# A change to a kernel

A Trainium2 kernel in raw Bass. Each change is traced through the code before it is run; then its result is given, and at the end why.

## The inputs

From the reference program:

~~~python
D_MODEL = 1024
BATCH = 1
SEQ = 512
DEPTH = 1
GRID_W = 64
CTX_LEN = 256
N_FOURIER_GROUPS = 4
FOURIER_GROUP_W = 128
FOURIER_W = N_FOURIER_GROUPS * FOURIER_GROUP_W
N_HEADS = 8
QK_NOPE = 64
QK_ROPE = 32
HEAD_QK = QK_NOPE + QK_ROPE
V_DIM = 64
Q_LORA = 256
KV_LORA = 128
MLA_W = N_HEADS * V_DIM
N_BRANCH = 2
D_FF = 4 * D_MODEL
D_IN = FOURIER_W + Q_LORA + KV_LORA + QK_ROPE + N_BRANCH * D_MODEL
ROPE_THETA = 10000.0
Q_BLOCK = 128
EPS = 1e-6
D_MIX = D_MODEL
D_CONV = D_MIX // 2
D_MLSTM = D_MIX - D_CONV
N_HEADS_2 = 4
HEAD_DIM = D_MLSTM // N_HEADS_2
CONV_WIDTH = 31
QK_CONV_WIDTH = 4
CHUNK = 128
N_GROUPS = 4
EXPERTS_PER_GROUP = 8
N_EXPERTS = N_GROUPS * EXPERTS_PER_GROUP
TOP_K = 2
D_EXPERT = D_MODEL // 2
MOE_BLOCK = 256
F_BIAS_LO = 3.0
F_BIAS_HI = 6.0
D_IN_2 = 2 * D_CONV + 4 * D_MLSTM + 2 * N_HEADS_2
_drawn_inputs = setup_inputs
def setup_inputs(seed=0):
    out = dict(first_inputs(seed))
    for name, value in second_inputs(seed + 1).items():
        if name != "x":
            out[name + "_2"] = value
    return out
def setup_inputs(seed=0):
    import zlib
    import numpy as np
    out = dict(_drawn_inputs(seed))
    spreads = {}
    factors = {'ctx': 3.928,
     'norm1_g': 4.459,
     'b_gate': 8.0,
     'q_norm_g': 8.0,
     'kv_norm_g': 8.0,
     'q_gain': 8.0,
     'k_gain': 8.0,
     'conv_b_2': 3.221,
     'conv_ln_g_2': 4.904,
     'conv_ln_b_2': 4.77,
     'qk_conv_b_2': 5.825,
     'mlstm_norm_g_2': 3.062,
     'norm_ffn_g_2': 2.908,
     'router_group_b_2': 8.0,
     'router_expert_b_2': 5.622,
     'final_norm_g_2': 2.806}
    for name, (base, spread) in spreads.items():
        noise = np.random.default_rng([zlib.crc32(name.encode()), seed]).standard_normal(out[name].shape)
        drawn = base * np.exp(spread * noise) if base else spread * noise
        out[name] = __import__('jax').numpy.asarray(drawn.astype(out[name].dtype))
    for name, factor in factors.items():
        out[name] = (out[name] * factor).astype(out[name].dtype)
    return out
~~~

## The kernel

This version passes the check below. Parts that the changes do not touch are left out, as marked.

~~~python
from contextlib import ExitStack
import concourse.bass as bass
from concourse import mybir
import numpy as np
F32 = mybir.dt.float32
FR = mybir.dt.float32r
BF = mybir.dt.bfloat16
I32 = mybir.dt.int32
U32 = mybir.dt.uint32
ALU = mybir.AluOpType
ACT = mybir.ActivationFunctionType
AX = mybir.AxisListType
# ... lines 13 to 76 left out
    at, n = {}, 0
    for name, w in VECTORS:
        at[name] = n
        n += w
    return at, n
def unit_table():
    units, at = [], {}
    def put(key, w, k0, k1, n0, n1):
        at.setdefault(key, []).append(len(units))
        units.append((w, k0, k1, n0, n1))
# ... lines 87 to 89 left out
    def wide(key, w, k0, k1, n0, n1, step=256):
# ... lines 91 to 134 left out
        assert self.real or key not in self.value, key
# ... lines 136 to 139 left out
    def done(self, *key):
        if key == (None,):
            return None, 0
        if not self.real:
            return None, 0
        name, n = self.value[key]
        return self.sem(name), n
# ... lines 147 to 160 left out
    def wait_ge(self, sem, value):
        if sem is not None and value > 0 and self.seen.get(id(sem), 0) < value:
            self.e.wait_ge(sem, value)
            self.seen[id(sem)] = value
class Bank:
    def __init__(self, i, t, before):
        self.i, self.t, self.before = i, t, before
class Banks:
# ... lines 169 to 171 left out
    def restart(self):
        self.at = {}
        self.freed, self.held, self.turn = [(None,)] * len(self.tiles), set(), 0
    def take(self, key, freed, hold=False):
# ... lines 176 to 179 left out
        assert key not in self.at, key
# ... lines 181 to 184 left out
        self.at[key] = b
# ... lines 186 to 194 left out
def build(nc, A, out, ctx):
    def sb(name, shape, dt=F32):
        return ctx.enter_context(nc.sbuf_tensor(name, shape, dt))
    book = Book(lambda name: ctx.enter_context(nc.semaphore(name)))
    done = book.done
# ... lines 200 to 203 left out
    def at(name, off, shape, dt=F32):
        made[name] = made.get(name, 0) + 1
        t = nc.alloc_sbuf_tensor_at(f"{name}{made[name]}", [P] + list(shape), dt, offset=base0 + 4 * off, align_bytes=4)
        return t[tuple(slice(None) for _ in range(len(shape) + 1))]
    O_HH, O_CST, O_SCR, O_RST, O_RAW, O_HL, PH = 4112, 12352, 13712, 14736, 15248, 21392, 33680
    ccols, cw = layout_constants()
    cst = at("cst", O_CST, [cw])
    def C(name):
        o, w = ccols[name]
        return cst[:, o:o + w]
    ident = C("ident")
    columns, width = vector_columns()
    vec = sb("vec", [P, width])
    modc = sb("modc", [P, 48, 2])
    mc = sb("mc", [P, 4, 2])
    sil = sb("sil", [P, 16])
    silh = sb("silh", [P, 4, 8], FR)
    rowbuf = sb("rowbuf", [4, 512])
    A1, A2 = sb("A1", [P, 8, 2]), sb("A2", [P, 8])
    oneD, oneQ = sb("oneD", [P, 4]), sb("oneQ", [P, 4])
    oneK, one1, one5 = sb("oneK", [P, 128]), sb("one1", [P, 128]), sb("one5", [P, 128])
    eps, warm = sb("eps", [P, 1]), sb("warm", [P, 1])
    z32 = sb("z32", [P, 32])
    rcol = sb("rcol", [P, 16])
    wifs = sb("wifs", [P, 8, 40], FR)
    wifH, wifL = wifs[:, :, 0:36], wifs[:, :, 4:40]
    z4, mp, dec, nml = sb("z4", [4, 128]), sb("mp", [4, 8]), sb("dec", [4, 4]), sb("nml", [4, 4])
    acol, wcol, dbc, ecol = (sb(n, [P, 4, 4]) for n in ("acol", "wcol", "dbc", "ecol"))
    rb = sb("rb", [P, 36])
    ovi = sb("ovi", [1, 16], I32)
    idt, gsl = sb("idt", [P, NBLK], U32), sb("gsl", [P, NBLK])
    keep = sb("keep", [P, 48])
    fs = sb("fs", [P, 8])
    sqs = sb("sqs", [P, 512])
    nst = sb("nst", [P, 4, 4])
    dmax, vsum = sb("dmax", [P, 16]), sb("vsum", [P, 16])
    scr = at("scr", O_SCR, [2, 512])
    rst = at("rst", O_RST, [512])
    mod_sum = {j: (sqs, rst)[j % 2] for j in range(4, 12)}
    xT = at("xT", 0, [DK, T])
    hH, hL = at("hH", O_HH, [DK, T], FR), at("hL", O_HH + 4096, [DK, T], FR)
    hd_ = nc.dram_tensor("h_scratch", [T, D], F32, kind="Internal").ap()
    od = nc.dram_tensor("sum_scratch", [T, D], F32, kind="Internal").ap()
    ps = Banks([ctx.enter_context(nc.psum_tensor(f"ps{i}", [P, 512], F32)) for i in range(8)])
    def col(name, i=0):
        return vec[:, columns[name] + i:columns[name] + i + 1]
    def cols(name, n):
        return vec[:, columns[name]:columns[name] + n]
    def bcol(i):
        return col("b_in_2", i)
    class Place:
        def __init__(self, off):
            self.off, self.loads, self.last = off, 0, None
    class Unit:
        pass
    raw_ring = [Place(O_RAW + 2048 * i) for i in range(3)]
    half_ring = [Place(O_HL + 4096 * i) for i in range(3)]
    units = []
    FIRST_RAW = {3: PH + 4096, 4: PH + 12192, 5: PH + 10144, 9: PH + 8192}
    FIRST_HALF = {8: (PH, PH + 2048), 9: (PH + 4096, PH + 15456)}
    def stream(view, k, n, split=True):
        u = Unit()
        u.n, u.view, u.split = len(units), view, split
        w = k * n
        if u.n in FIRST_RAW:
            r = Place(FIRST_RAW[u.n])
        else:
            r = raw_ring.pop(0)
            raw_ring.append(r)
        u.place = r.off
        u.flat = at("raw", r.off, [2048])[:, 0:w]
        u.raw = u.flat.rearrange("p (k n) -> p k n", k=k)
        u.raw_before, r.last = r.last, u
        u.blocks, u.half_keys = None, []
        if split:
            if u.n in FIRST_HALF:
                hi, lo = FIRST_HALF[u.n]
                h = Place(hi)
            else:
                h = half_ring.pop(0)
                half_ring.append(h)
                hi, lo = h.off, h.off + 2048
            u.half_off = hi
            u.hi = at("whi", hi, [w], FR).rearrange("p (k n) -> p k n", k=k)
            u.lo = at("wlo", lo, [w], FR).rearrange("p (k n) -> p k n", k=k)
            u.half_keys = [("pe", "use", h.last.n)] if h.last else []
            h.last = u
# ... lines 291 to 296 stand in the diff
    third = half_ring[2]
    WINOGRAD = {n: ch for ch in range(1, 4) for n in order["up", ch]}
    BEHIND = {n for ch in range(1, 4) for n in order["dn", ch]}
    for i, (name, k0, k1, n0, n1) in enumerate(table):
        if i == order["g"][0]:
            while half_ring[0].off != O_HL + 4096:
                half_ring.append(half_ring.pop(0))
        if i == order["wo"][0]:
            FIRST_RAW[i], FIRST_RAW[i + 1], FIRST_RAW[i + 2] = O_HH, O_HH + 2048, O_RST
            while half_ring[0].off != O_HL:
                half_ring.append(half_ring.pop(0))
        if i == order["cg"][0]:
            half_ring.remove(third)
        w = (k1 - k0) * (n1 - n0)
        if i in WINOGRAD:
            u = units[stream(A["streamed"][i, :, 0:w], k1 - k0, n1 - n0, False)]
            c = order["up", WINOGRAD[i]].index(i)
            if i == order["up", 1][0]:
                block_user.update({(h.off - O_HL) // 1024 + j: ("pe", "use", h.last.n) for h in half_ring for j in range(4)})
            first = (half_ring[0].off - O_HL) // 1024 + 7 * c
# ... lines 317 to 324 stand in the diff
            continue
# ... lines 326 to 332 stand in the diff
    U_G, U_WO, U_OUT = order["g"], order["wo"], order["out"]
    U_UP, U_DN = [order["up", ch] for ch in range(4)], [order["dn", ch] for ch in range(4)]
    STEPS = [(n, None, 4 * c + 3) for c, n in enumerate(U_DN[0])]
    STEP_AT = {n: 4 * c for c, n in enumerate(U_DN[0])}
    for ch in range(1, 4):
        for n in U_UP[ch] + U_DN[ch]:
            STEP_AT[n] = STEPS[-1][2] + 1
            STEPS += [(n, j, STEP_AT[n] + j) for j in range(7)] if n in WINOGRAD else [(n, None, STEP_AT[n] + 3)]
    U_QK, U_CG, U_CA, U_V, U_O, U_OUT2 = (order[n] for n in ("qk", "cg", "ca", "v", "o", "out2"))
    MODS = MOD_FIRST
    def expert_units(what, x):
        k, n = (2, 1024) if what == "d" else (4, 512)
        return [stream(A["experts"][x, 2 * "gud".index(what) + h], k, n) for h in range(2)]
    half_ring.append(Place(third.off))
    U_E = {("g", 0): expert_units("g", 0)}
    raw_ring.append(Place(PH + 6144))
    half_ring.append(Place(PH + 12288))
    U_E["u", 0] = expert_units("u", 0)
    for x in range(1, NEXP):
        if x == 2:
            raw_ring.append(Place(PH + 8192))
        U_E["g", x] = expert_units("g", x)
        if x == 1:
            raw_ring[0:0] = [Place(PH), Place(PH + 2048)]
        for what in "du" if x + 1 < NEXP else "ud":
            U_E[what, x - (what == "d")] = expert_units(what, x - (what == "d"))
    U_E["d", NEXP - 1] = expert_units("d", NEXP - 1)
    FIFTH = min(u.n for u in units if u.place == PH + 8192 and u.n > U_OUT2[3])
    AFTER = {U_KV: (("dve", "lo", 3),), U_E["u", 0][0]: (("pe", "den", 3), ("pe", "sum", 11, 3)), U_E["g", 1][1]: (("pe", "gN", 7),)}
    ctxT = at("ctxT", PH + 6144, [8, 256])
    hcH, hcL = at("hcH", PH + 8192, [8, 256], FR), at("hcL", PH + 10240, [8, 256], FR)
    y = at("y", PH, [8, 512])
    qraw, kvraw = at("qraw", PH, [2, 512]), at("kvraw", PH + 1024, [768])
    qln, kvn = at("qln", PH + 12672, [2, 512]), at("kvn", PH + 13696, [768])
    kr = at("kr", PH + 14464, [768])[0:32]
    fT, AB = at("fT", PH + 2048, [4, 512]), at("AB", PH + 4096, [4, 2, 256])
    fE = at("fE", PH + 6144, [4, 2, 256])
    fmH, fmL = at("fmH", PH + 8192, [4, 512], FR), at("fmL", PH + 10240, [4, 512], FR)
    ga = at("ga", PH + 8192, [8, 512])
    attH, attL = at("attH", PH + 4096, [4, 512], FR), at("attL", PH + 6144, [4, 512], FR)
    V = at("V", O_RAW + 1536, [6, 4, 3, 64])
    PT = [at("PT", O_HH + 4608, [6, 512]), at("PT", PH + 12288, [6, 512])]
    wqb = at("wqb", PH + 4096, [2, 768])
    qgs = [at("qgs", PH + 6144 + 512 * i, [256]) for i in range(2)]
    qtm = [at("qtm", PH + 6400 + 512 * i, [256]) for i in range(2)]
    krg, ktm = at("krg", PH + 7168, [6, 32]), at("ktm", PH + 7360, [4, 32])
    QH = [at("QH", o, [512], FR) for o in (O_HH + 7680, PH + 15872)]
    QL = [at("QL", o, [512], FR) for o in (PH + 15360, O_HL + 11264)]
    ropet = at("ropet", PH + 5632, [4, 64])
    kt, qt = at("kt", O_HL, [6, 768]), at("qt", O_HL + 4608, [4, 768])
    KH = [at("KH", O_HL + 8192 + 768 * i, [768], FR) for i in range(2)]
    KL = [at("KL", O_HL + 9728 + 768 * i, [768], FR) for i in range(2)]
    krr, Gb = at("krr", O_HL + 7680, [6, 32]), at("Gb", PH + 5888, [2, 32])
    mxs = at("mxs", O_HL + 11904, [2, 2, 4])
# ... lines 387 to 395 stand in the diff
    p1s, u2s, w34 = rst[:, 0:256], rst[:, 256:512], sqs.rearrange("p (i t) -> p i t", i=2)
    quad = scr.rearrange("p m t -> p (m t)")
    def block_source(n, j):
        r = units[n].raw
        return (r[:, 0:4, 0:128], S2, S1, S3, r[:, 4:8, 0:128], r[:, 4:8, 128:256], S4)[j]
    def block_low(n, j):
        return ("dve", "lo", n) if j == 6 else ("dve", "low", n, j)
    up, acc = at("up", PH, [4, 542]), at("acc", PH + 2168, [4, 512])
    qkp, qkc = at("qkp", PH + 4216, [8, 515]), at("qkc", PH + 8336, [8, 512])
    vN, og = at("vN", PH + 12432, [4, 512]), at("og", PH + 14480, [4, 512])
    wif = at("wif", PH + 16528, [8, 8])
    sg = acc
    lsq = [scr[:, 0, :], scr[:, 1, :], at("lsq", O_HL + 8192, [512]), at("lsq", O_HL + 8704, [512])]
    MIXED = 20
    COMING = (4, 5, 0, 1, 2, 3, 6, 7)
    diag = [C("dftc")[:, 0:128], C("dftc")[:, 128:256]]
    brow = rowbuf[0:1, :]
    g5 = at("g5", O_HL + 8192, [5, 512])
    aa, bc, Mm, wi, ws = (g5[0:4, i, :] for i in range(5))
    ig, lf, em = aa, Mm, bc
    t0_ = rst[0:4, :]
    St = [at("St", O_HL + 10752 + 384 * h, [3, 128]) for h in range(4)]
    Wm = [at("Wm", PH + 4216 + 512 * h, [512]) for h in range(4)]
    z = [at("z", PH + 6264 + 512 * h, [512]) for h in range(4)]
    qi = [qkc[:, h, :] for h in range(4)]
    kw = [at("kw", PH + 6264 + 512 * h, [4, 128]) for h in range(4)]
    wr = at("wr", PH + 8192, [8, 36])
    fgb = at("fgb", PH + 11264, [1024])
    gdiag, R1 = at("gdiag", PH + 12288, [8, 128]), at("R1", PH + 11264, [8, 128], FR)
    xN, hN = at("xN", PH, [4, 1024]), at("hN", PH + 4096, [4, 1024])
    cursor = [PH + 8192 + 288]
    def tmp(name, *shape, dt=F32):
        n = 1
        for s_ in shape:
            n *= s_
        v = at(name, cursor[0], list(shape), dt)
        cursor[0] += n if dt != BF else n // 2
        return v
    L = tmp("L", 4, 36)
    gm, gi, ee, pg = tmp("gm", 4), tmp("gi", 4), tmp("ee", 4, 4), tmp("pg", 4)
    oh4, pen4, eg = tmp("oh4", 4, 4), tmp("pen4", 4, 4), tmp("eg", 4, 32)
    v1, v2, i1, i2 = tmp("v1", 4), tmp("v2", 4), keep[:, 0:4], keep[:, 4:8]
    O12, Ot, e8 = tmp("O12", 2, 4, 32), tmp("Ot", 8, 32, dt=FR), tmp("e8", 2, 4, 32)
    Og, Og8 = tmp("Og", 8, 64, dt=FR), e8.rearrange("p k i c -> p (k i) c")
    O8 = O12.rearrange("p k i c -> p (k i) c")
    O1, O2, e2 = O12[:, 0], O12[:, 1], e8[:, 0]
    gk, dd = sb("gk", [P, 2, 4]), tmp("dd", 4)
    AS, triB, oneB = tmp("AS", 4, 32, dt=BF), tmp("triB", 128, dt=BF), tmp("oneB", 128, dt=BF)
    p12, q12, b12, u12 = keep[:, 8:16], tmp("q12", 8), tmp("b12", 8), tmp("u12", 8)
    cnt, nov, ob, oi = keep[:, 16:48], tmp("nov", 32), tmp("ob", 32), tmp("oi", 32)
    ovt, ovm, ovf = tmp("ovt", 8, 32), tmp("ovm", 8, 32), tmp("ovf", 8)
    tv, ob8, Rtg = tmp("tv", 2, 32), tmp("ob8", 8, 8), Ot[:, :, 0:24]
    slots = tmp("slots", 136)
    iot, valt = slots[:, 0:128], slots[:, 128:136]
    R1o = at("R1o", O_HL + 8192, [8, 128], FR)
    assert cursor[0] <= PH + 8192 + 3072, cursor
    NXG = 4
    xg = [at("xg", 1024 * i, [1024]) for i in range(NXG)]
    xH = [at("xH", O_HH + 1024 * i, [8, 128], FR) for i in range(2)]
    xL = [at("xL", O_HH + 2048 + 1024 * i, [8, 128], FR) for i in range(2)]
    aH = [at("aH", O_HH + 4096 + 512 * i, [4, 128], FR) for i in range(2)]
    aL = [at("aL", O_HH + 5120 + 512 * i, [4, 128], FR) for i in range(2)]
    ac = [at("ac", O_HH + 6144 + 512 * i, [512]) for i in range(2)]
    yb = [at("yb", o, [1024]) for o in (O_HH + 7168, PH + 4096, PH + 5120)]
    OW = at("OW", O_RAW, [3, 4096])
    OXT, OAT = at("OXT", O_HH, [8, 128]), at("OAT", O_HH + 4096, [4, 128])
    OXG, OAC, OYB = xg[0], ac[0], yb[0]
    NPE, NACT, NDVE = 5, 4, 4
    Y, Ysq = at("Y", O_HL, [4, 1024]), at("Ysq", O_HL + 4096, [4, 1024])
    SC = float(96) ** -0.5
    so = {n: ctx.enter_context(nc.semaphore("o_" + n)) for n in ("ld", "xg", "pe", "act", "dve", "st", "sl", "tab", "step", "one", "made")}
    def tri(w, x):
        return [(w[0], x[0]), (w[0], x[1]), (w[1], x[0])]
    def wx(u, m0, mw, hi, lo, n0=0, n1=T, nk=8):
        prs = []
        for k in range(nk):
            prs += tri((u.hi[:, k, m0:m0 + mw], u.lo[:, k, m0:m0 + mw]), (hi[:, k, n0:n1], lo[:, k, n0:n1]))
        return prs
    def hs(h):
        return slice(256 * h, 256 * h + 256)
# ... lines 476 to 497 left out
    def pe_program(p):
# ... lines 499 to 695 left out
        for key, mw, m0 in (("kv", 128, 0), ("kr", 32, 128)):
# ... lines 697 to 887 left out
        def project(name, ns, hi, lo, ready, norm=None):
# ... lines 889 to 905 left out
        def seven(ch, c, n):
# ... lines 907 to 911 left out
            t1, t2, t3, t4 = ((TH[i], TL[i]) for i in range(4))
            def product(j, bank, half, right):
                hi, lo, _ = units[n].blocks[j]
# ... lines 915 to 918 left out
                ins.then_inc(*p.inc("block", n, j))
# ... lines 920 to 934 left out
        for ch in range(4):
# ... lines 936 to 960 left out
            project("dn%d" % ch, U_DN[ch], UH, UL, lambda k: ("dve", "ul", ch, k), 6 if ch == 3 else None)
# ... lines 962 to 1308 left out
    def act_program(p):
        e = p.e
        ahead, at_ = 2, [0]
        def convert(n):
# ... lines 1313 to 1317 left out
            for key in u.half_keys:
# ... lines 1319 to 1521 left out
            if h > 1:
                p.wait_ge(*done("pe", "v", h - 2))
            for j in range(6):
                p.wait_ge(*done("pe", "st", h, j))
                e.activation(PT[h % 2][:, j, :], ps["st", h, j].t[:, :], ACT.Exp, scale=SC).then_inc(*p.inc("e", h, j))
        def values(h):
            o = 64 * (h % 2)
            p.wait_ge(*done("dve", "av", h))
            copy(attH[o:o + 64, h // 2, :], scr[o:o + 64, 1, :], p.inc("att", h))
        prepare(0)
        for h in range(8):
            shift(h)
            if h < 7:
                prepare(h + 1)
            if h:
                values(h - 1)
            exponents(h)
            if h == 6:
                convert(U_WO[0])
                convert(U_WO[1])
        values(7)
        p.stage("merge")
        for half, n in enumerate(U_WO):
            use(n)
            for m in range(4 * half, 4 * half + 4):
                p.wait_ge(*done("dve", "wos", m))
                copy(hH[:, m, :], scr[:, m % 2, :], p.inc("mrg", m))
        def project_normed(name, ns, norm, before, shift):
            for c, n in enumerate(ns[0:3]):
                use(n)
                for m in (2 * c, 2 * c + 1):
                    p.wait_ge(*done("dve", name, m))
                    square_next(norm, m, xT[:, m, :], *(before(2 - m) if m else (None,)))
            use(ns[3])
            root_next(norm)
            def square_half(m, h):
                p.wait_ge(*done("dve", name, m, *part(h)))
                p.wait_ge(*done("dve", "sqa", norm, m - 2))
                e.activation(scr[:, m % 2, hs(h)], xT[:, m, hs(h)], ACT.Square).then_inc(*p.inc("sq", norm, m, *part(h)))
            def root_half(h):
                p.wait_ge(*done("pe", "sum", norm, 7, *part(h)))
                e.activation(rcol[:, 2 * h:2 * h + 2], ps[("norm", norm) + part(h)].t[:, 0:2], ACT.Sqrt, bias=eps[:, :]).then_inc(
                    *p.inc("rs", norm, *part(h)))
            def rounded_half(ds, h):
                for d in ds:
                    p.wait_ge(*done("dve", "ns", norm, d, *part(h)))
                    if shift:
                        e.activation(hH[:, d, hs(h)], scr[:, d % 2, hs(h)], ACT.Identity, bias=shift(d)).then_inc(
                            *p.inc("nh", norm, d, *part(h)))
                    else:
                        e.activation(hH[:, d, hs(h)], scr[:, d % 2, hs(h)], ACT.Copy).then_inc(
                            *p.inc("nh", norm, d, *part(h)))
            square_half(6, 0)
            square_half(7, 0)
            root_half(0)
            square_half(6, 1)
            rounded_half(range(3), 0)
            square_half(7, 1)
            rounded_half(range(3, 5), 0)
            root_half(1)
            rounded_half(range(5, 8), 0)
            rounded_half(range(8), 1)
        p.wait_ge(*done("pe", "modT", 11))
        project_normed("out", U_OUT, 5, lambda m: ("dve", "mrg", 6 + m), lambda d: modc[:, 24 + d, 0:1])
        p.stage("mlp")
        p.wait_ge(*done("pool", "z32"))
        e.activation(wifs[:, :, :], z32[:, 0:8].unsqueeze(2).broadcast_to([P, 8, 40]), ACT.Copy).then_inc(*p.inc("wif0"))
        p.wait_ge(*done("dma", "wif"))
        p.wait_ge(*done("act", "wif0"))
        for q in range(2):
            copy(wifH[:, :, 32 * q:32 * q + 4], wif[:, :, 4 * q:4 * q + 4], p.inc("wif", q))
        step = [0]
        def ready(last):
            while step[0] < len(STEPS) and STEPS[step[0]][2] <= last:
                n, j, _ = STEPS[step[0]]
                step[0] += 1
                if j is None:
                    if n >= at_[0]:
                        convert(n)
                    continue
# ... lines 1602 to 1608 stand in the diff
            e.activation(quad, quad, ACT.Relu).then_inc(*p.inc("r", ch, c))
        def squared(ch, c):
            p.wait_ge(*done("act", "r", ch, c))
            p.wait_ge(*done("pe", "chunk", ch - 1))
            e.activation(UH[:, 2 * c:2 * c + 2, :], scr[:, :, :], ACT.Square).then_inc(*p.inc("uh2", ch, c))
            e.activation(quad, quad, ACT.Square).then_inc(*p.inc("us", ch, c))
        def seven(ch, c, n):
            g = STEP_AT[n]
            ready(g + 11)
            if c:
                positive(ch, c - 1)
            ready(g + 12)
            p.wait_ge(*done("pe", "block", n, 1))
            if n != U_UP[1][0]:
                p.wait_ge(*done("dve", "c11", *((ch, c - 1) if c else (ch - 1, 3))))
            copy(p1s, ps["a", ch, c].t[:, 0:256], p.inc("p1s", ch, c))
            if c:
                squared(ch, c - 1)
            ready(g + 17)
            if c == 3:
                positive(ch, c)
                squared(ch, c)
        for ch in range(4):
            for c, n in enumerate(U_UP[ch]):
                if n in WINOGRAD:
                    seven(ch, c, n)
                    continue
                use(n)
                for m in (2 * c, 2 * c + 1):
                    p.wait_ge(*done("pe", "up", ch, m))
                    p.wait_ge(*done("dve", "ul", ch, m - 2) if m > 1 else done("dve", "nl", 5, 6 + m))
                    e.activation(scr[:, m % 2, :], ps["up", ch, m].t[:, :], ACT.Relu).then_inc(*p.inc("u1", ch, m))
                    p.wait_ge(*done("dve", "u2", ch, m))
                    copy(UH[:, m, :], scr[:, m % 2, :], p.inc("uh", ch, m))
            if ch < 3:
                for c, n in enumerate(U_DN[ch]):
                    ready(STEP_AT[n] + 11)
                    if ch == 0 and c < 2:
                        for i in (2 * c, 2 * c + 1):
                            p.wait_ge(*done("pool", "t", i))
                            copy(TH[i], tsum[i], p.inc("th", i))
            else:
                project_normed("dn3", U_DN[3], 6, lambda m: ("dve", "ul", 3, 6 + m), None)
        convert(U_CG[1])
        p.stage("mix")
        ahead = 1
        use(U_CG[1])
        b = ps["ig",]
        p.wait_ge(*done("pe", "ig"))
        e.activation(ig, b.t[0:4, :], ACT.Identity, bias=col("b_i")[0:4]).then_inc(*p.inc("ig"))
        e.activation(lf, b.t[32:36, :], ACT.Identity, bias=col("b_f")[0:4]).then_inc(*p.inc("lf0"))
        p.wait_ge(*done("act", "lf0"))
        p.wait_ge(*done("pe", "spread", 6))
        e.activation(t0_, lf, ACT.Abs).then_inc(*p.inc("t0", 0))
        p.wait_ge(*done("act", "t0", 0))
        e.activation(t0_, t0_, ACT.Exp, scale=-1.0).then_inc(*p.inc("t0", 1))
        p.wait_ge(*done("act", "t0", 1))
        e.activation(t0_, t0_, ACT.Ln, bias=one1[0:4, 0:1]).then_inc(*p.inc("t0", 2))
        for m in range(4):
            p.wait_ge(*done("pe", "cg", m))
            e.activation(sg[:, m, :], ps["cg", m].t[:, :], ACT.Sigmoid, bias=bcol(4 + m)).then_inc(*p.inc("cg", m))
        use(U_CA[0])
        for c in range(4):
            sl = slice(c * 128, (c + 1) * 128)
            p.wait_ge(*done("dve", "negM"))
            e.activation(wi[:, sl], Mm[:, sl], ACT.Exp, bias=mp[:, c:c + 1]).then_inc(*p.inc("wi", c))
            e.activation(ws[:, sl], aa[:, sl], ACT.Exp, bias=Mm[:, c * 128 + 127:c * 128 + 128]).then_inc(*p.inc("ws", c))
            e.activation(dec[:, c:c + 1], mp[:, c:c + 1], ACT.Exp, bias=Mm[:, c * 128 + 127:c * 128 + 128]).then_inc(
                *p.inc("dec", c))
        e.activation(em, em, ACT.Exp, scale=-1.0).then_inc(*p.inc("em"))
        use(U_CA[1])
        def gated(m):
            p.wait_ge(*done("dve", "cv", m))
            p.wait_ge(*done("dve", "qkc", m - 2) if m > 1 else done("dve", "nl", 6, 6 + m))
            e.activation(scr[:, m % 2, :], qkc[:, m, :], ACT.Sigmoid).then_inc(*p.inc("qks", m))
        for c, n in enumerate(U_QK):
            use(n)
            for m in (2 * c, 2 * c + 1):
                p.wait_ge(*done("pe", "qk", m))
                p.wait_ge(*done("pool", "z2"))
# ... lines 1689 to 1893 left out
    def dve_program(p):
# ... lines 1895 to 1968 left out
        def normed(n, src, gain, shift, hi, lo, before, d0=0, d1=8):
# ... lines 1970 to 2283 left out
        def project(name, ns, scale, before, norm=None, gain=None, shift=None, coming=None, behind=None):
# ... lines 2285 to 2311 left out
        def ready(last):
            while step[0] < len(STEPS) and STEPS[step[0]][2] <= last:
# ... lines 2314 to 2320 left out
                hi, lo, _ = units[n].blocks[j]
                p.wait_ge(*done("act", "high", n, j))
                TT(lo, block_source(n, j), hi.bitcast(F32), ALU.subtract, *block_low(n, j)[1:])
        def lower_up(ch, m):
            p.wait_ge(*done("act", "uh", ch, m))
            TT(UL[:, m, :], scr[:, m % 2, :], UH[:, m, :].bitcast(F32), ALU.subtract, "ul", ch, m)
        def lower_pair(ch, c):
            p.wait_ge(*done("act", "us", ch, c))
            e.tensor_tensor(UL[:, 2 * c:2 * c + 2, :], scr[:, :, :], UH[:, 2 * c:2 * c + 2, :].bitcast(F32),
                            ALU.subtract).then_inc(*p.inc("ul", ch, 2 * c))
            p.also("ul", ch, 2 * c + 1)
        def seven(ch, c, n):
# ... lines 2333 to 2335 left out
            p.wait_ge(*done("pe", "block", n, 1))
# ... lines 2337 to 2341 left out
            p.wait_ge(*done("pe", "block", n, 3))
# ... lines 2343 to 2347 left out
            p.wait_ge(*done("pe", "block", n, 4))
            TT(quad[:, 0:256], d[:, 0:256], p1s, ALU.add, "c11", ch, c)
            ready(g + 14)
            p.wait_ge(*done("pe", "block", n, 6))
# ... lines 2352 to 2354 left out
        def lower_sum(i):
            p.wait_ge(*done("act", "th", i))
            TT(TL[i], tsum[i], TH[i].bitcast(F32), ALU.subtract, "tl", i)
# ... lines 2358 to 2888 left out
    def overflow(p, body, first):
        e = p.e
        if book.real:
            n = e.value_load(ovi[0:1, 8:9], min_val=0, max_val=NOV)
            def blocks(j):
                with e.If(n > j):
# ... lines 2895 to 2900 left out
                    if j + 1 < NOV:
                        blocks(j + 1)
            blocks(0)
# ... lines 2904 to 3065 left out
    block = ctx.enter_context(nc.Block())
    @block.tensor
    def _(e):
        pe_program(Engine(book, "pe", e))
    @block.scalar
    def _(e):
        act_program(Engine(book, "act", e))
    @block.vector
    def _(e):
        dve_program(Engine(book, "dve", e))
    @block.gpsimd
    def _(e):
        pool_program(Engine(book, "pool", e))
    @block.sync
# ... lines 3080 to 3100 left out
    units, _ = unit_table()
# ... lines 3102 to 3142 left out
~~~

## The check

Each version is built for the chip and then run in the instruction-level simulator with its race detector on. The run must end, and the outputs must be finite and agree with the reference within bounds. A version can fail by a data race, a semaphore race, a deadlock, NaN or inf, wrong values, a read of memory that it has not written, or a refusal by the build. The simulator fills memory that was never written with NaN and refuses most reads of bytes that still belong to an earlier tile. The race detector takes semaphore waits and drains, with what follows from them, as order. Queue order serves between TensorE's matmuls and transposes, except in the row-tile case below; on another engine it does not order a compute instruction's write after an earlier compute instruction's read, whatever the distance. It also counts as data races, when nothing orders them, two engines on one PSUM bank and 32-partition quadrant, reads included; two matmuls from different row tiles of one tiling mode into one bank and quadrant; and two Pool instructions in which different Q7 cores both read or both write the same 16 partitions, the cores being counted from each operand's start partition. A wait on an engine's compute instruction covers its earlier compute instructions. Most reads of SBUF or PSUM bytes last written under another tensor's name are refused, padding included.

## Change 1, to the kernel above

~~~diff
--- before.py
+++ after.py
@@ -291,6 +291,7 @@
         units.append(u)
         return u.n
     BLOCKS = ("a11", "s2", "s1", "s3", "a12", "a22", "s4")
+    BLOCK = 16
     block_user = {}
     table, order = unit_table()
     unsplit = [n for j in range(4, 12) for n in order["mod", j]]
@@ -317,8 +318,11 @@
             u.split, u.blocks = True, []
             for j in range(7):
                 b = (first + j) % 12
-                hi = at("bhi", O_HL + 1024 * b, [4, 128], FR)
-                u.blocks.append((hi, at("blo", O_HL + 1024 * b + 512, [4, 128], FR), block_user[b]))
+                o = O_HL + BLOCK + 1024 * b
+                before = [block_user[b]]
+                if b % 4 == 3 and b < 11 and block_user[b + 1][1] == "use":
+                    before.append(block_user[b + 1])
+                u.blocks.append((at("bhi", o, [4, 128], FR), at("blo", o + 512, [4, 128], FR), before))
                 block_user[b] = ("pe", "block", i, j)
             if c == 3:
                 half_ring.append(half_ring.pop(0))
@@ -326,7 +330,7 @@
         stream(A["streamed"][i, :, 0:w], k1 - k0, n1 - n0, name != "dfts" and i not in unsplit)
         if i in BEHIND:
             b0 = (units[i].half_off - O_HL) // 1024
-            units[i].half_keys = sorted({block_user[b0 + j] for j in range(4)})
+            units[i].half_keys = sorted({block_user[b0 + j] for j in range(-1 if b0 else 0, 4)})
             block_user.update({b0 + j: ("pe", "use", i) for j in range(4)})
     U_MOD = {j: order["mod", j] for j in range(12)}
     U_Q, U_KV, U_F, U_DFT, U_WF = order["q"][0], order["kv"][0], order["f"], order["dft"], order["wf"]
@@ -387,9 +391,9 @@
     ssk, ssq = at("ssk", O_HL + 7936, [6, 8]), at("ssq", O_HL + 7984, [4, 8])
     krss = at("krss", O_HL + 8016, [6])
     wkvb = at("wkvb", PH + 15232, [1024])
-    UH, UL = at("UH", PH, [8, 512], FR), at("UL", PH + 4096, [8, 512], FR)
-    TH = [at("TH", PH + 8192 + 2048 * i, [4, 256], FR) for i in range(4)]
-    TL = [at("TL", PH + 9216 + 2048 * i, [4, 256], FR) for i in range(4)]
+    UH, UL = at("UH", PH + 128, [8, 512], FR), at("UL", PH + 4224, [8, 512], FR)
+    TH = [at("TH", PH + 8320 + 2048 * i, [4, 256], FR) for i in range(4)]
+    TL = [at("TL", PH + 9344 + 2048 * i, [4, 256], FR) for i in range(4)]
     freed = [at("freed", O_HH + 4096 * i, [DK, T])[:, 0:4, 256:512] for i in (1, 0)]
     tsum = [freed[0], freed[1], freed[0], freed[1]]
     S1, S2, S3, S4 = (freed[i // 2][:, :, 128 * (i % 2):128 * (i % 2) + 128] for i in range(4))
@@ -1602,7 +1606,8 @@
                 at_[0] = n + 1
                 hi, _, before = units[n].blocks[j]
                 p.wait_ge(*(done("pool", BLOCKS[j], n) if j in (1, 2, 3, 6) else done("dma", "u", n)))
-                p.wait_ge(*done(*before))
+                for key in before:
+                    p.wait_ge(*done(*key))
                 copy(hi, block_source(n, j), p.inc("high", n, j))
         def positive(ch, c):
             p.wait_ge(*done("dve", "c1221", ch, c))
~~~

### Trace

1. The hunks in order.
 - `BLOCK = 16` is a word offset.
 - Each Winograd block b moves from `O_HL + 1024*b` to `O_HL + 16 + 1024*b`. Its third field becomes a list, which gains `block_user[b + 1]` when `b % 4 == 3`, b < 11 and that user is a "use".
 - For `BEHIND` units (the dn units of chunks 1 to 3), `half_keys` now also takes `block_user[b0 - 1]` unless b0 is 0.
 - `UH`, `UL`, `TH` and `TL` move up by 128 words.
 - The ScalarE step loop waits on every key of the list.

2. Space. Is anything overrun by the moved tensors? O_HL is 21392 and PH is 33680, so the region holds 12288 words, or 12 blocks. Block 11 now ends at 21392 + 16 + 12288 = PH+16. UH spans PH+128..4224 and UL PH+4224..8320. TH[0] starts at PH+8320, and TL[3] spans PH+15488..16512. `wif` starts at PH+16528, so 16 words stay free. The 16-word spill of block 11 misses UH. Later tensors such as `up` at PH lie over bytes whose last mlp readers are matmuls. The waits of their writers are in left-out lines.

3. Block against block. Block b covers [1024b+16, 1024b+1040) and block b+1 starts at 1024b+1040. They are disjoint. DVE and PE unpack `hi, lo, _` and ignore the list, and ScalarE loops over it. Operand types are unchanged, and 64 bytes is a multiple of the element size, as the Trainium skill's SBUF page requires.

4. Block against a dn unit in the next place. Block 3 or 7 spills into the first 16 words of place 1 or 2. If the last user there is a "use", the added key orders ScalarE's high write after it. DVE's low write waits `done("act", "high", n, j)`, so it follows too. For b % 4 below 3, block b+1's dn user is also block b's user, or an earlier PE instruction than block b's user. The overwrite side is closed.

5. Dn unit over an old spill. The place order is needed here. At `wo` the ring is rotated to place 0. With two wo units, four out, four up0 and four dn0, places run wo 0,1; out 2,0,1,2; up0 0,1,2,0; dn0 1,2,0,1. So up1 starts with place 2 in front, and b starts at 8. Its 28 blocks end at b = 11: the last users of 0..4 are c=2, j=2..6, and those of 5..11 are c=3, j=0..6. At c == 3 the ring rotates once, so dn1 takes places 0, 1, 2, 0.

6. Keys of those units.
 - dn1[0]: b0 = 0, keys from blocks 0..3. Then `block_user.update({b0 + j: ("pe", "use", i) ...})` makes block 3's user ("pe","use",dn1[0]).
 - dn1[1]: b0 = 4, range(-1, 4) reads blocks 3..7. Block 3 now yields ("pe","use",dn1[0]), because the update ran one unit earlier.
 - dn1[2]: b0 = 8, and block 7 yields the use of dn1[1].
 - dn1[3]: b0 = 0, with no extra key.
 So the conversion of dn1[1] gains a wait for PE to finish with dn1[0]. Before the change its keys were only blocks 4..7. Does PE reach that point without anything ScalarE issues later?

7. Steps. Let up1[0] start at step S. The up units take 7 steps each: S, S+7, S+14, S+21. Then STEP_AT is S+28 for dn1[0], with its conversion at S+31. dn1[1] is at S+32, converting at S+35. dn1[2] converts at S+39. ScalarE's `seven(1, 3, n)` has g = S+21:
 - `ready(g + 11)` = S+32 adds nothing: dn1[0] was already converted by `ready(g + 17)` = S+31 of `seven(1, 2, n)`.
 - `ready(g + 12)` = S+33 adds nothing.
 - `copy(p1s, ...)`, then `squared(ch, 2)`.
 - `ready(g + 17)` = S+38 reaches S+35 and calls `convert(dn1[1])`.
 - Only after that come `positive(ch, 3)` and `squared(ch, 3)`.
 `convert` runs `for key in u.half_keys:`. Its body is left out, but this is the list of keys to be met before the halves are overwritten.

8. What the use of dn1[0] needs. PE runs `project("dn%d" % ch, U_DN[ch], UH, UL, lambda k: ("dve", "ul", ch, k), ...)`. A dn unit gives outputs m = 2c and 2c+1, as `project_normed` pairs them, over all eight k. So its products need ("dve","ul",1,7). That mark comes from `lower_pair(1, 3)`, which waits `done("act", "us", ch, c)` for c = 3, and that increment is in ScalarE's `squared(1, 3)`.

9. The cycle. ScalarE stands at dn1[1]'s conversion waiting for PE use dn1[0]. PE waits for ul(1, 7), DVE's `lower_pair(1, 3)` behind that mark waits for us(1, 3), and us(1, 3) is behind the stopped ScalarE wait. The Trainium skill's PSUM page states ScalarE's queue is strict FIFO, so the later square cannot overtake. Could `seen` skip the wait? It skips only a value already waited for on that semaphore, and no earlier ScalarE line waits for a PE mark after dn1[0].

10. Does this hang on the counted places of step 5? From one chunk to the next the front place moves by one rotation plus four units, which is 5, or 2 modulo 3. The three dn groups therefore start at places 0, 2 and 1 in some order. Every start but 2 puts the second unit at b0 = 4 or 8 directly behind the first. At least two chunks meet the cycle whatever the start.

11. The list keys on the blocks in chunk 2: block 7 (c=0, j=3, step S+47) waits for use dn1[2]. It is reached by `ready(STEP_AT[n] + 11)` at dn1[2], when UH and UL of chunk 1 are complete, so PE needs nothing later from ScalarE there except already converted units. No second cycle shows.

12. Weighing. The moved addresses close. The extra key in `half_keys` picks up the neighbouring dn unit, not the old block, and makes ScalarE wait for work that needs its own later squares. That happens on every schedule, in chunk 1 by the count in step 5. The forecast is a hang before any output is complete.

Verdict before the run: it deadlocks (chance of passing: 5 in 100).

### Result

The version deadlocked.

~~~text
DeadlockException: Deadlock detected!
simulate(): machine quiescent with 56 timeline(s) still parked — deadlock:
  core 0 I-11018: parked on SemWait { wait: SyncWait { sync_type: semaphore, id: 117, ant_name: Some("pe_mlp"), wait_mode: sem_ge_imm, wait_value: Some(48), wait_reg: None }, receive_overhead_ns: 8 }
  core 0 I-13686: parked on SemWait { wait: SyncWait { sync_type: semaphore, id: 127, ant_name: Some("act_hi"), wait_mode: sem_ge_imm, wait_value: Some(38), wait_reg: None }, receive_overhead_ns: 7 }
[cut]
~~~

## Trying a fix

Steps 6 to 9 found it. The parked waits, pe_mlp at 48 and act_hi at 38, likely are ScalarE's wait for dn1[0] and another engine waiting behind it. The neighbour key in half_keys must be kept only while its user is a Winograd block.

~~~diff
--- before.py
+++ after.py
@@ -331,5 +331,6 @@
         if i in BEHIND:
             b0 = (units[i].half_off - O_HL) // 1024
-            units[i].half_keys = sorted({block_user[b0 + j] for j in range(-1 if b0 else 0, 4)})
+            spill = b0 and block_user[b0 - 1][1] == "block"
+            units[i].half_keys = sorted({block_user[b0 + j] for j in range(-1 if spill else 0, 4)})
             block_user.update({b0 + j: ("pe", "use", i) for j in range(4)})
     U_MOD = {j: order["mod", j] for j in range(12)}
~~~

Where the neighbour's user is a dn unit, that unit's earlier ScalarE conversion already waited for the spilling block, so the dropped key loses no order. Where it is a block, the key stays: dn2[0] and dn3[0] wait for c=3, j=6 at `ready(g + 17)` of `seven(ch, 2, n)`, ahead of the p1s copy of c=3. If left-out PE lines make that product need p1s, a second deadlock follows. Separate banks make this unlikely, and the offsets stay disjoint. Chance of passing: 70 in 100.

The patched version passed the check.

The run confirms that the waits no longer close a cycle and that the values and races pass; the patched version was not run on a chip. The patch cures the fault: the moved blocks and the guard against a block's spill stay. It gives up no part of the change. The waits of `dn2[0]` and `dn3[0]` for c = 3, j = 6 did not deadlock, though the try's remark about banks guessed at left-out PE lines.

## Why change 1 failed

The deciding rule comes from the code: a wait must not depend on work issued after it on the same engine. Before the change a dn unit's keys were only its own place's blocks, so `dn1[1]` did not wait for the use of `dn1[0]`. A chip would hang too, since the Trainium skill's page on debugging hangs calls an unsatisfiable set of semaphore waits a usual cause.

The trace in hindsight. The forecast was right. Steps 6 to 9 decided it, and they hold: the neighbour's key, the conversion at S+35 inside `ready(g + 17)` = S+38, and the squares behind it.

Step 5 took the unit order from the left-out table, and step 8 took PE's waits from a left-out project body. Step 7 took the wait from the left-out body of `convert`. The recount agrees: blocks 5..11 at c = 3, dn places 0, 1, 2, 0, and starts 0, 2, 1 over the chunks.

The result settles that the waits close a cycle. It does not name the unit. The patched version keeps the list keys of step 11, so they do not deadlock.

To carry over. When a wait key is looked up in a table that is updated as units are laid out, check which unit the entry names at that moment. Then check that its completion needs nothing the waiting engine issues after the wait.
